# A change to a kernel

A Trainium2 kernel in Tile. Each change is traced through the code before it is run; then its result is given, and at the end why.

## The inputs

From the reference program:

~~~python
D_MODEL = 1024
BATCH = 1
SEQ = 256
DEPTH = 2
CHUNK = 64
Q_BLOCK = 128
ATTN_HEADS = 4
ATTN_WIDTH = D_MODEL // 2
ATTN_HEAD_DIM = ATTN_WIDTH // (2 * ATTN_HEADS)
POOL_WINDOWS = (2, 4, 8, 16)
POOL_GROUPS = len(POOL_WINDOWS)
POOL_WIDTH = D_MODEL // 4
POOL_GROUP_DIM = POOL_WIDTH // POOL_GROUPS
LRU_WIDTH = D_MODEL // 4
LRU_BLOCKS = 4
LRU_BLOCK_DIM = LRU_WIDTH // LRU_BLOCKS
LRU_C = 8.0
CONV_WIDTH = 4
MIX_WIDTH = ATTN_WIDTH + POOL_WIDTH + LRU_WIDTH
IN_WIDTH = 3 * ATTN_WIDTH + POOL_WIDTH + 2 * LRU_WIDTH
IN_SPLITS = (ATTN_WIDTH, 2 * ATTN_WIDTH, 3 * ATTN_WIDTH,
             3 * ATTN_WIDTH + POOL_WIDTH, 3 * ATTN_WIDTH + POOL_WIDTH + LRU_WIDTH)
D_FF = ((8 * D_MODEL // 3 + 127) // 128) * 128
N_EXPERTS = 8
TOP_K = 2
MOE_BLOCK = 256
LN_EPS = 1e-5
HEAD_NORM_EPS = 1e-5
kernel_name = 'hybrid_diffattn_pool_rglru_moe_deepnorm'
~~~

The reference program's inputs, by name, type and shape:

~~~text
x: float32 [1, 256, 1024]
w_in: float32 [2, 1024, 2304]
w_out: float32 [2, 1024, 1024]
attn_lambda: float32 [2, 4, 64]
attn_subln_g: float32 [2, 128]
pool_w: float32 [2, 4, 64, 64]
pool_scale: float32 [2, 256]
conv_w: float32 [2, 4, 256]
conv_b: float32 [2, 256]
lru_wa: float32 [2, 4, 64, 64]
lru_ba: float32 [2, 256]
lru_wi: float32 [2, 4, 64, 64]
lru_bi: float32 [2, 256]
lru_lambda: float32 [2, 256]
ln1_g: float32 [2, 1024]
ln1_b: float32 [2, 1024]
ln2_g: float32 [2, 1024]
ln2_b: float32 [2, 1024]
ffn_w_gate: float32 [1, 1024, 2816]
ffn_w_up: float32 [1, 1024, 2816]
ffn_w_down: float32 [1, 2816, 1024]
router_w: float32 [1, 1024, 8]
moe_w_gate: float32 [1, 8, 1024, 2816]
moe_w_up: float32 [1, 8, 1024, 2816]
moe_w_down: float32 [1, 8, 2816, 1024]
~~~

## The kernel

This version passes the check below.

~~~python
import math
from contextlib import ExitStack
import concourse.bass as bass
from concourse import mybir
from concourse._compat import with_exitstack
from concourse.masks import make_identity
F32 = mybir.dt.float32
F32R = mybir.dt.float32r
I32 = mybir.dt.int32
AF = mybir.ActivationFunctionType
ALU = mybir.AluOpType
AX = mybir.AxisListType
PSUM = bass.MemoryType.PSUM
P = 128
T = 256
NT = T // P
D = 1024
KD = D // P
DEPTH = 2
HEADS = 4
HD = 64
ATT = 512
LRU_C = 8.0
DFF = 2816
NE = 8
LN_EPS = 1e-5
HEAD_EPS = 1e-5
ALPHA = (2.0 * DEPTH) ** 0.25
NEG = -1.0e30
FC = 512
RAW_BUFS = 8
MORE_BUFS = 4
SPLIT_BUFS = 5
def bcast_rows(ap, offset, n):
    return bass.AP(tensor=ap.tensor, offset=ap.offset + offset, ap=[[0, P], [1, n]])
@with_exitstack
def trunk(ctx, tc, x, w_in, w_out, col_params, row_params, block_params,
          ln1_g, ln1_b, ln2_g, ln2_b, ffn_w_gate, ffn_w_up, ffn_w_down,
          router_w, moe_w_gate, moe_w_up, moe_w_down, out):
    nc = tc.nc
    vec, act, gp, pe = nc.vector, nc.scalar, nc.gpsimd, nc.tensor
    const = ctx.enter_context(tc.tile_pool(name="const", bufs=1))
    rawp = ctx.enter_context(tc.tile_pool(name="rawp", bufs=RAW_BUFS))
    hip = ctx.enter_context(tc.tile_pool(name="hip", bufs=SPLIT_BUFS))
    lop = ctx.enter_context(tc.tile_pool(name="lop", bufs=SPLIT_BUFS))
    dense = ctx.enter_context(ExitStack())
    mid = dense.enter_context(tc.tile_pool(name="mid", bufs=1))
    accp = dense.enter_context(tc.tile_pool(name="accp", bufs=4, space=PSUM))
    mmp = dense.enter_context(tc.tile_pool(name="mmp", bufs=3, space=PSUM))
    tpp = dense.enter_context(tc.tile_pool(name="tpp", bufs=1, space=PSUM))
    rings = [rawp] * RAW_BUFS
    taken = [0]
    def raw_tile(shape):
        pool = rings[taken[0] % len(rings)]
        taken[0] += 1
        raw = pool.tile(shape, F32, tag="raw", name="raw")
        return raw
    def weight(src, halves=False):
        _, na, nb = src.shape
        raw = raw_tile([P, na, nb])
        for s in (slice(0, na // 2), slice(na // 2, na)) if halves else (slice(0, na),):
            nc.sync.dma_start(raw[:, s, :], src[:, s, :])
        parts = []
        for a0 in range(0, na, na // 2):
            s = slice(a0, a0 + na // 2)
            hi = hip.tile([P, na // 2, nb], F32R, tag="hi", name="hi")
            act.copy(hi, raw[:, s, :])
            lo = lop.tile([P, na // 2, nb], F32R, tag="lo", name="lo")
            vec.tensor_sub(lo, raw[:, s, :], hi.bitcast(F32))
            parts += [(hi[:, i, :], lo[:, i, :]) for i in range(na // 2)]
        return parts
    def part(w, s):
        return w[0][:, s], w[1][:, s]
    def cols(w, c0, n):
        return w[:, c0:c0 + n].rearrange("(k p) n -> p k n", p=P)
    def rows(w, k0, n):
        return w[k0 * P:(k0 + n) * P, :].rearrange("(k p) n -> p k n", p=P)
    def split_to(hi, lo, src):
        act.copy(hi, src)
        vec.tensor_sub(lo, src, hi.bitcast(F32))
    def mm3(ps, lhs, rhs, first, last):
        (lh, ll), (rh, rl) = lhs, rhs
        pe.matmul(ps, lh, rh, start=first, stop=False)
        pe.matmul(ps, lh, rl, start=False, stop=False)
        pe.matmul(ps, ll, rh, start=False, stop=last)
    x_nat = const.tile([P, NT, D], F32, tag="x_nat", name="x_nat")
    ident = const.tile([P, P], F32, tag="ident", name="ident")
    make_identity(nc, ident)
    NPAR = 36
    base = {nm: 16 + 4 * i for i, nm in enumerate(("conv_b", "ba", "bi", "lam", "psc"))}
    par = mid.tile([P, NPAR], F32, tag="par", name="par")
    negl = mid.tile([P, DEPTH], F32, tag="negl", name="negl")
    clam = mid.tile([P, 4], F32, tag="clam", name="clam")
    gsub = mid.tile([P, DEPTH, P], F32, tag="gsub", name="gsub")
    rt_raw = const.tile([P, KD, NE], F32, tag="rt_raw", name="rt_raw")
    cnt = mid.tile([P, 2, T], F32, tag="cnt", name="cnt")
    bd = mid.tile([P, 3, DEPTH, 2, P], F32, tag="bd", name="bd")
    def pcol(nm, l, h):
        c = base[nm] + 2 * l + h
        return par[:, c:c + 1]
    def conv_col(l, j, h):
        c = (l * 4 + j) * 2 + h
        return par[:, c:c + 1]
    expo = const.tile([P, 8], F32, tag="expo", name="expo")
    gp.memset(expo, -0.5)
    def rsqrt(dst, src, scale, eps, n):
        gp.tensor_scalar(dst, src, float(scale), float(eps), op0=ALU.mult, op1=ALU.add)
        gp.tensor_tensor(dst, dst, expo[:, :n], op=ALU.pow)
    def layer_norm(ln, xs, dst, g_t, b_t, t):
        st = ln.tile([P, 2, 6], F32, tag="st", name="st", bufs=2)
        for n in range(2):
            vec.bn_stats(st[:, n, :], xs[:, n * 512:(n + 1) * 512])
        mv = ln.tile([P, 2], F32, tag="mv", name="mv", bufs=2)
        vec.bn_aggr(mv, st.rearrange("p a b -> p (a b)"))
        rs = ln.tile([P, 1], F32, tag="rs", name="rs", bufs=2)
        rsqrt(rs, mv[:, 1:2], 1.0, LN_EPS, 1)
        for n in range(2):
            s = slice(n * 512, (n + 1) * 512)
            vec.scalar_tensor_tensor(dst[:, s], xs[:, s], mv[:, 0:1], g_t[:, s], op0=ALU.subtract, op1=ALU.mult)
            vec.scalar_tensor_tensor(dst[:, s], dst[:, s], rs, b_t[:, s], op0=ALU.mult, op1=ALU.add)
    def transposed_split(tpp, src, hi, lo, t):
        for h in range(2):
            tp = tpp.tile([P, 4, P], F32, tag="tp", name="tp")
            for k in range(4):
                pe.transpose(tp[:, k, :], src[:, (4 * h + k) * P:(4 * h + k + 1) * P], ident)
            s = (slice(None), slice(4 * h, 4 * h + 4), slice(t * P, (t + 1) * P))
            split_to(hi[s], lo[s], tp)
    def gb(g, b, l):
        g_b = raw_tile([P, 2, D])
        nc.sync.dma_start(g_b[:, 0, :], bcast_rows(g, l * D, D))
        nc.sync.dma_start(g_b[:, 1, :], bcast_rows(b, l * D, D))
        return g_b[:, 0, :], g_b[:, 1, :]
    def new_xT():
        return (mid.tile([P, KD, T], F32R, tag="xh", name="xh"), mid.tile([P, KD, T], F32R, tag="xl", name="xl"))
    def project(src, c0):
        w = weight(cols(src, c0, 256))
        ps = mmp.tile([P, 2, T], F32, tag="mm", name="mm")
        for c in range(2):
            s = slice(c * P, (c + 1) * P)
            for k in range(KD):
                mm3(ps[:, c, :], part(w[k], s), (xT[0][:, k, :], xT[1][:, k, :]), k == 0, k == KD - 1)
        return ps
    def project_rows(ps, w, t):
        tok = slice(t * P, (t + 1) * P)
        for k in range(KD):
            mm3(ps, (xT[0][:, k, tok], xT[1][:, k, tok]), w[k], k == 0, k == KD - 1)
    def tmp(i, shape, name):
        tile = mid.tile(shape, F32, tag="t%d" % i, name=name)
        return tile
    few = mid.tile([P, 16], F32, tag="few", name="few")
    gp.iota(few, pattern=[[1, 16]], base=1, channel_multiplier=0, allow_small_or_imprecise_dtypes=True)
    vec.reciprocal(few, few)
    for g, w in enumerate((2, 4, 8, 16)):
        s = slice((g % 2) * 64, (g % 2) * 64 + 64)
        gp.memset(cnt[s, g // 2, :], 1.0 / w)
        gp.tensor_copy(cnt[s, g // 2, 0:w], few[s, 0:w])
    par_rows = mid.tile([NPAR, P], F32, tag="t2", name="par_rows")
    lv = mid.tile([P, DEPTH, 2, 2, HD], F32, tag="pT", name="lv")
    gp.memset(bd, 0.0)
    gp.dma_start(par_rows, col_params)
    def load_params():
        for j in range(2):
            s = slice(j * 64, (j + 1) * 64)
            nc.sync.dma_start(bd[s, :, :, :, s].rearrange("c n l h d -> c (n l h) d"),
                              block_params.rearrange("n l (h j) c d -> j c (n l h) d", j=2)[j])
        n = DEPTH * 4 * HD
        nc.sync.dma_start(lv.rearrange("p l a b d -> p (l a b d)"), bcast_rows(row_params, 0, n))
        nc.sync.dma_start(gsub.rearrange("p l d -> p (l d)"), bcast_rows(row_params, n, DEPTH * P))
        nc.sync.dma_start(rt_raw, router_w.rearrange("o (k p) e -> p (o k) e", p=P))
    def params():
        tp = tpp.tile([P, 4, P], F32, tag="tp", name="tp")
        pe.transpose(tp[:, 0, 0:NPAR], par_rows, ident[0:NPAR, 0:NPAR])
        vec.tensor_copy(par, tp[:, 0, 0:NPAR])
        lamc = par[:, base["lam"]:base["lam"] + 4]
        sp = {k: mid.tile([P, 4], F32, tag="sp" + k, name="sp" + k) for k in "atsqp"}
        act.activation(sp["a"], lamc, AF.Abs)
        act.activation(sp["t"], sp["a"], AF.Exp, scale=-1.0)
        vec.tensor_scalar_add(sp["s"], sp["t"], 2.0)
        vec.reciprocal(sp["s"], sp["s"])
        vec.tensor_mul(sp["s"], sp["s"], sp["t"])
        vec.tensor_mul(sp["q"], sp["s"], sp["s"])
        vec.tensor_scalar_mul(sp["p"], sp["q"], 1.0 / 17)
        for n in (15, 13, 11, 9, 7, 5, 3):
            vec.scalar_tensor_tensor(sp["p"], sp["p"], 1.0 / n, sp["q"], op0=ALU.add, op1=ALU.mult)
        vec.scalar_tensor_tensor(sp["p"], sp["p"], 1.0, sp["s"], op0=ALU.add, op1=ALU.mult)
        vec.tensor_scalar(sp["t"], lamc, -1.0, 0.0, op0=ALU.mult, op1=ALU.max)
        vec.scalar_tensor_tensor(sp["p"], sp["p"], 2.0, sp["t"], op0=ALU.mult, op1=ALU.add)
        vec.tensor_scalar_mul(clam, sp["p"], -LRU_C)
    def row_forms():
        lvp = mid.tile([P, DEPTH, 2, HD], F32, tag="lvp", name="lvp")
        vec.tensor_mul(lvp, lv[:, :, :, 0, :], lv[:, :, :, 1, :])
        lvs = mid.tile([P, DEPTH, 2], F32, tag="lvs", name="lvs")
        vec.reduce_sum(lvs, lvp, axis=AX.X)
        lve = mid.tile([P, DEPTH, 2], F32, tag="lve", name="lve")
        act.activation(lve, lvs, AF.Exp)
        for l in range(DEPTH):
            lam_init = 0.8 - 0.6 * math.exp(-0.3 * l)
            vec.scalar_tensor_tensor(negl[:, l:l + 1], lve[:, l, 1:2], -lam_init, lve[:, l, 0:1],
                                     op0=ALU.add, op1=ALU.subtract)
            vec.tensor_scalar_mul(gsub[:, l, :], gsub[:, l, :], 1.0 - lam_init)
    def mixer(l, mixT):
        v = mid.tile([P, NT, ATT], F32, tag="v", name="v")
        if l == 0:
            nc.sync.dma_start(x_nat[:, 0, :], x[0:P, :])
        w = [weight(cols(w_in[l], 2 * ATT, 256), l == 0)]
        if l == 0:
            nc.sync.dma_start(x_nat[:, 1, :], x[P:2 * P, :])
            for t in range(NT):
                transposed_split(tpp, x_nat[:, t, :], xT[0], xT[1], t)
        w += [weight(cols(w_in[l], 2 * ATT + 256, 256))]
        for t in range(NT):
            ps = mmp.tile([P, 2, 256], F32, tag="mm", name="mm")
            for c in range(2):
                project_rows(ps[:, c, :], w[c], t)
            act.copy(v[:, t, :], ps.rearrange("p a b -> p (a b)"))
            if l == 0 and t == 0:
                params()
        ps = project(w_in[l], 1792)
        xr = tmp(0, [P, 2, 3 + T], "xr")
        gp.memset(xr[:, :, 0:3], 0.0)
        act.copy(xr[:, :, 3:], ps)
        qT = mid.tile([P, HEADS, T], F32, tag="qT", name="qT")
        kT = mid.tile([P, HEADS, T], F32, tag="kT", name="kT")
        def qk(dst, c0, c):
            act.copy(dst[:, 2 * c:2 * c + 2, :], project(w_in[l], c0 + 256 * c))
        qk(qT, 0, 0)
        if l == 0:
            load_params()
        qk(kT, ATT, 0)
        if l == 0:
            row_forms()
        xc = tmp(1, [P, 2, T], "xc")
        for h in range(2):
            vec.tensor_scalar(xc[:, h, :], xr[:, h, 0:T], conv_col(l, 0, h), pcol("conv_b", l, h),
                              op0=ALU.mult, op1=ALU.add)
            for j in range(1, 4):
                vec.scalar_tensor_tensor(xc[:, h, :], xr[:, h, j:j + T], conv_col(l, j, h), xc[:, h, :],
                                         op0=ALU.mult, op1=ALU.add)
        gates = {}
        for n, nm, b in ((1, "wa", "ba"), (2, "wi", "bi")):
            pg = mmp.tile([P, 2, T], F32, tag="mm", name="mm")
            for h in range(2):
                pe.matmul(pg[:, h, :], bd[:, n, l, h, :], xc[:, h, :], start=True, stop=True)
            gt = tmp(n + 1, [P, 2, T], "gate_" + nm)
            for h in range(2):
                act.activation(gt[:, h, :], pg[:, h, :], AF.Sigmoid, bias=pcol(b, l, h))
            gates[nm] = gt
        av = tmp(4, [P, 2, T], "av")
        th = tmp(0, [P, 2, T], "th")
        for h in range(2):
            c_ = clam[:, 2 * l + h:2 * l + h + 1]
            act.activation(av[:, h, :], gates["wa"][:, h, :], AF.Exp, scale=c_)
            act.activation(th[:, h, :], gates["wa"][:, h, :], AF.Tanh, scale=c_)
        a2 = tmp(5, [P, 2, T], "a2")
        vec.tensor_mul(a2, av, av)
        vec.scalar_tensor_tensor(a2, a2, 1.0, th, op0=ALU.add, op1=ALU.mult)
        act.activation(a2, a2, AF.Sqrt, scale=-1.0)
        vec.tensor_mul(gates["wi"], gates["wi"], xc)
        vec.tensor_mul(a2, a2, gates["wi"])
        hs = tmp(2, [P, 2, T], "hs")
        for h in range(2):
            vec.tensor_tensor_scan(hs[:, h, :], av[:, h, :], a2[:, h, :], 0.0, op0=ALU.mult, op1=ALU.add)
        ps = project(w_in[l], 2048)
        xg = tmp(0, [P, 2, T], "xg")
        act.copy(xg, ps)
        gl = tmp(1, [P, 2, T], "gl")
        vec.tensor_mul(gl, xg, xg)
        vec.tensor_scalar(gl, gl, 0.044715, 1.0, op0=ALU.mult, op1=ALU.add)
        vec.tensor_mul(gl, gl, xg)
        act.activation(gl, gl, AF.Tanh, scale=math.sqrt(2.0 / math.pi))
        vec.scalar_tensor_tensor(gl, gl, 1.0, xg, op0=ALU.add, op1=ALU.mult)
        vec.scalar_tensor_tensor(gl, gl, 0.5, hs, op0=ALU.mult, op1=ALU.mult)
        split_to(mixT[0][:, 6:8, :], mixT[1][:, 6:8, :], gl)
        ps = project(w_in[l], 1536)
        PAD = 16
        L = PAD + T
        up = tmp(6, [P, 2, L], "up")
        gp.memset(up[:, :, 0:PAD], 0.0)
        act.copy(up[:, :, PAD:], ps)
        s2 = tmp(0, [P, 2, L], "s2")
        s4 = tmp(1, [P, 2, L], "s4")
        s8 = tmp(3, [P, L], "s8")
        s16 = tmp(4, [P, L], "s16")
        gp.tensor_add(s2[:, :, 1:L], up[:, :, 1:L], up[:, :, 0:L - 1])
        gp.tensor_add(s4[:, :, 3:L], s2[:, :, 3:L], s2[:, :, 1:L - 2])
        gp.tensor_add(s8[:, 7:L], s4[:, 1, 7:L], s4[:, 1, 3:L - 4])
        gp.tensor_add(s16[:, 15:L], s8[:, 15:L], s8[:, 7:L - 8])
        pm = tmp(5, [P, 2, T], "pm")
        vec.tensor_mul(pm[0:64, 0, :], s2[0:64, 0, PAD:], cnt[0:64, 0, :])
        vec.tensor_mul(pm[64:, 0, :], s4[64:, 0, PAD:], cnt[64:, 0, :])
        vec.tensor_mul(pm[0:64, 1, :], s8[0:64, PAD:], cnt[0:64, 1, :])
        vec.tensor_mul(pm[64:, 1, :], s16[64:, PAD:], cnt[64:, 1, :])
        vec.tensor_sub(pm, pm, up[:, :, PAD:])
        qk(qT, 0, 1)
        qk(kT, ATT, 1)
        pg = mmp.tile([P, 2, T], F32, tag="mm", name="mm")
        for h in range(2):
            pe.matmul(pg[:, h, :], bd[:, 0, l, h, :], pm[:, h, :], start=True, stop=True)
        for h in range(2):
            act.activation(mixT[0][:, 4 + h, :], pg[:, h, :], AF.Copy, scale=pcol("psc", l, h))
            vec.scalar_tensor_tensor(mixT[1][:, 4 + h, :], pg[:, h, :], pcol("psc", l, h),
                                     mixT[0][:, 4 + h, :].bitcast(F32), op0=ALU.mult, op1=ALU.subtract)
        probs = []
        for b in range(NT):
            ke = (b + 1) * P
            hpb = 512 // ke
            tok = slice(b * P, (b + 1) * P)
            sc = []
            for h0 in range(0, HEADS, hpb):
                for m in range(2):
                    pt = mmp.tile([P, hpb, ke], F32, tag="mm", name="sc")
                    r = slice(m * HD, (m + 1) * HD)
                    for j in range(hpb):
                        pe.matmul(pt[:, j, :], qT[r, h0 + j, tok], kT[r, h0 + j, 0:ke], start=True, stop=True)
                    sc.append((h0, m, pt))
            nm = mid.tile([P, 2, HEADS], F32, tag="nm", name="nm")
            rs = mid.tile([P, 2, HEADS], F32, tag="rs%d" % b, name="rs_")
            pr = mid.tile([P, 2, HEADS, ke], F32, tag="pr%d" % b, name="pr")
            for h0, m, pt in sc:
                hs_ = slice(h0, h0 + hpb)
                vec.memset(pt[0:64, :, ke - 64:ke], NEG)
                vec.tensor_reduce(nm[:, m, hs_], pt, axis=AX.X, op=ALU.max)
                vec.tensor_scalar_mul(nm[:, m, hs_], nm[:, m, hs_], -(HD ** -0.5))
                for j in range(hpb):
                    act.activation(pr[:, m, h0 + j, :], pt[:, j, :], AF.Exp, bias=nm[:, m, h0 + j:h0 + j + 1],
                                   scale=HD ** -0.5, accum_out=rs[:, m, h0 + j:h0 + j + 1])
            ratio = mid.tile([P, HEADS], F32, tag="ratio", name="ratio")
            vec.reciprocal(ratio, rs[:, 1, :])
            vec.scalar_tensor_tensor(ratio, ratio, negl[:, l:l + 1], rs[:, 0, :], op0=ALU.mult, op1=ALU.mult)
            vec.reciprocal(rs[:, 0, :], rs[:, 0, :])
            for h in range(HEADS):
                vec.scalar_tensor_tensor(pr[:, 0, h, :], pr[:, 1, h, :], ratio[:, h:h + 1], pr[:, 0, h, :],
                                         op0=ALU.mult, op1=ALU.add)
            probs.append((pr, rs))
        for b in range(NT):
            pr, rs = probs[b]
            tok = slice(b * P, (b + 1) * P)
            pT = mid.tile([P, NT, HEADS, P], F32, tag="pT", name="pT")
            for kt in range(b + 1):
                tp = tpp.tile([P, HEADS, P], F32, tag="tp", name="tp")
                for h in range(HEADS):
                    pe.transpose(tp[:, h, :], pr[:, 0, h, kt * P:(kt + 1) * P], ident)
                act.copy(pT[:, kt, :, :], tp)
            po = mmp.tile([P, HEADS, P], F32, tag="mm", name="mm")
            for h in range(HEADS):
                for kt in range(b + 1):
                    pe.matmul(po[:, h, :], pT[:, kt, h, :], v[:, kt, h * P:(h + 1) * P], start=(kt == 0), stop=(kt == b))
            yo = tmp(3 + b, [P, HEADS, P], "yo")
            sq = tmp(5, [P, P], "sq")
            ms = mid.tile([P, HEADS], F32, tag="ms", name="ms")
            for h in range(HEADS):
                act.activation(sq, po[:, h, :], AF.Square, scale=rs[:, 0, h:h + 1], accum_out=ms[:, h:h + 1])
            rr = mid.tile([P, HEADS], F32, tag="rr", name="rr")
            rsqrt(rr, ms, 1.0 / (2 * HD), HEAD_EPS, HEADS)
            vec.tensor_mul(rr, rr, rs[:, 0, :])
            for h in range(HEADS):
                vec.scalar_tensor_tensor(yo[:, h, :], po[:, h, :], rr[:, h:h + 1], gsub[:, l, :],
                                         op0=ALU.mult, op1=ALU.mult)
            tp = tpp.tile([P, HEADS, P], F32, tag="tp", name="tp")
            for h in range(HEADS):
                pe.transpose(tp[:, h, :], yo[:, h, :], ident)
            split_to(mixT[0][:, 0:4, tok], mixT[1][:, 0:4, tok], tp)
    def acc_banks():
        return [[accp.tile([P, 512], F32, tag="acc", name="acc") for n in range(2)] for t in range(NT)]
    def rows_times(pa, t, lhs, w, first, last):
        tok = slice(t * P, (t + 1) * P)
        for n in range(2):
            s = slice(n * 512, (n + 1) * 512)
            for k in range(2):
                mm3(pa[t][n], (lhs[0][:, k, tok], lhs[1][:, k, tok]), part(w[k], s), first and k == 0, last and k == 1)
    def residual_norm(pa, g_t, b_t, xs, t):
        for n in range(2):
            s = slice(n * 512, (n + 1) * 512)
            vec.scalar_tensor_tensor(xs[:, t, s], x_nat[:, t, s], ALPHA, pa[t][n], op0=ALU.mult, op1=ALU.add)
        layer_norm(const, xs[:, t, :], x_nat[:, t, :], g_t, b_t, t)
    def out_proj(l, mixT, then):
        pa = acc_banks()
        xs = mid.tile([P, NT, D], F32, tag="pr1", name="xs")
        blocks = (6, 4, 0, 2)
        lhs = lambda k0: [m[:, k0:k0 + 2, :] for m in mixT]
        w = weight(rows(w_out[l], blocks[0], 2))
        for t in range(NT):
            rows_times(pa, t, lhs(blocks[0]), w, True, False)
        g_t, b_t = gb(ln1_g, ln1_b, l)
        ws = [weight(rows(w_out[l], k0, 2)) for k0 in blocks[1:]]
        for t in range(NT):
            for k0, w in zip(blocks[1:], ws):
                rows_times(pa, t, lhs(k0), w, False, k0 == blocks[-1])
            residual_norm(pa, g_t, b_t, xs, t)
            then(t)
    def dense_ffn(then):
        NCH = DFF // 256
        hTs = {}
        def hT_tile(j):
            ht = mid.tile([P, 2, 2, T], F32R, tag=("qT", "kT", "v", "pT")[j % 4], name="hT")
            hTs[j] = (ht[:, 0, :, :], ht[:, 1, :, :])
            return hTs[j]
        def up_part(j):
            pg = project(ffn_w_gate[0], 256 * j)
            sg = tmp(j % 2, [P, 2, T], "sg")
            act.activation(sg, pg, AF.Silu)
            pu = project(ffn_w_up[0], 256 * j)
            vec.tensor_mul(sg, pu, sg)
            split_to(*hT_tile(j), sg)
        def rows_part():
            piece = lambda i: (ffn_w_gate, ffn_w_up)[i % 2][0]
            ws = [weight(cols(piece(i), 256 * (i // 2), 256)) for i in range(3)]
            ps = {}
            for t in range(NT):
                for j in range(2):
                    ps[t, j] = mmp.tile([P, 2, 256], F32, tag="mm", name="mm")
                for i in range(3):
                    project_rows(ps[t, i // 2][:, i % 2, :], ws[i], t)
                rows_h(t, 0, ps[t, 0])
            w = weight(cols(piece(3), 256, 256))
            for t in range(NT):
                project_rows(ps[t, 1][:, 1, :], w, t)
                rows_h(t, 1, ps[t, 1])
        def rows_h(t, j, ps):
            hT = hT_tile(j) if t == 0 else hTs[j]
            sg = tmp(2 + 2 * j + t, [P, 2, P], "sg")
            act.activation(sg, ps[:, 0, :].rearrange("p (a b) -> p a b", a=2), AF.Silu)
            vec.tensor_mul(sg, ps[:, 1, :].rearrange("p (a b) -> p a b", a=2), sg)
            tp = tpp.tile([P, 2, P], F32, tag="tp", name="tp")
            for k in range(2):
                pe.transpose(tp[:, k, :], sg[:, k, :], ident)
            tok = slice(t * P, (t + 1) * P)
            split_to(hT[0][:, :, tok], hT[1][:, :, tok], tp)
        rows_part()
        pa = acc_banks()
        for j in range(2, NCH):
            up_part(j)
            if j < NCH - 1:
                w = weight(rows(ffn_w_down[0], 2 * (j - 2), 2))
                for t in range(NT):
                    rows_times(pa, t, hTs[j - 2], w, j == 2, False)
        g_t, b_t = gb(ln2_g, ln2_b, 0)
        xs = mid.tile([P, NT, D], F32, tag="pr1", name="xs")
        js = range(NCH - 3, NCH)
        ws = [weight(rows(ffn_w_down[0], 2 * j, 2)) for j in js]
        for t in range(NT):
            for j, w in zip(js, ws):
                rows_times(pa, t, hTs[j], w, False, j == NCH - 1)
            residual_norm(pa, g_t, b_t, xs, t)
            then(t)
    def turn_x(t):
        transposed_split(tpp, x_nat[:, t, :], xT[0], xT[1], t)
    def mix_tile():
        return (mid.tile([P, KD, T], F32R, tag="mixh", name="mixh"), mid.tile([P, KD, T], F32R, tag="mixl", name="mixl"))
    xT = new_xT()
    mixT = mix_tile()
    mixer(0, mixT)
    xT = new_xT()
    out_proj(0, mixT, turn_x)
    xT_next = []
    def turn_next(t):
        if t == 0:
            xT_next.extend(new_xT())
        transposed_split(tpp, x_nat[:, t, :], *xT_next, t)
    dense_ffn(turn_next)
    xT = tuple(xT_next)
    mixT = mix_tile()
    mixer(1, mixT)
    R = lambda nm, shape, dt=F32: mid.tile(shape, dt, tag="r_" + nm, name="r_" + nm)
    ltri = R("ltri", [P, NE, NE])
    gp.memset(ltri, 1.0)
    gp.affine_select(ltri, ltri, pattern=[[1, NE], [-1, NE]], compare_op=ALU.is_gt, fill=0.0, base=0, channel_multiplier=0)
    before = R("before", [P, P])
    gp.memset(before, 1.0)
    gp.affine_select(before, before, pattern=[[1, P]], compare_op=ALU.is_gt, fill=0.0, base=0, channel_multiplier=-1)
    ones = R("ones", [P, P])
    gp.memset(ones, 1.0)
    lg = R("lg", [P, NT, NE])
    sel = R("sel", [P, NT, NE])
    place = const.tile([P, NT, NE], F32, tag="place", name="place")
    pp = []
    def route(t):
        xr_ = mid.tile([P, KD, P], F32, tag=("xh", "xl")[t], name="xr_")
        for h in range(2):
            tp = tpp.tile([P, 4, P], F32, tag="tp", name="tp")
            for k in range(4):
                pe.transpose(tp[:, k, :], x_nat[:, t, (4 * h + k) * P:(4 * h + k + 1) * P], ident)
            act.copy(xr_[:, 4 * h:4 * h + 4, :], tp)
        pl = mmp.tile([P, NE], F32, tag="mm", name="mm")
        for k in range(KD):
            pe.matmul(pl, xr_[:, k, :], rt_raw[:, k, :], start=(k == 0), stop=(k == KD - 1))
        vec.tensor_copy(lg[:, t, :], pl)
        le = lg[:, t, :, None].to_broadcast([P, NE, NE])
        lj = lg[:, t, None, :].to_broadcast([P, NE, NE])
        c1 = R("c1", [P, NE, NE])
        c2 = R("c2", [P, NE, NE])
        rank = R("rank", [P, NE])
        vec.tensor_tensor(c1, lj, le, op=ALU.is_gt)
        vec.tensor_tensor(c2, lj, le, op=ALU.is_equal)
        vec.tensor_mul(c2, c2, ltri)
        vec.tensor_add(c1, c1, c2)
        vec.reduce_sum(rank, c1, axis=AX.X)
        vec.tensor_scalar(sel[:, t, :], rank, 2.0, None, op0=ALU.is_lt)
        p_ = mmp.tile([P, NE], F32, tag="mm", name="mm")
        if t > 0:
            pe.matmul(p_, ones, sel[:, 0, :], start=True, stop=False)
        pe.matmul(p_, before, sel[:, t, :], start=(t == 0), stop=True)
        vec.scalar_tensor_tensor(place[:, t, :], p_, 1.0, sel[:, t, :], op0=ALU.add, op1=ALU.mult)
    out_proj(1, mixT, route)
    pc = mmp.tile([P, NE], F32, tag="mm", name="mm")
    for t in range(NT):
        pe.matmul(pc, ones, sel[:, t, :], start=(t == 0), stop=(t == NT - 1))
    count = const.tile([P, NE + 1], I32, tag="count", name="count")
    vec.tensor_copy(count[:, 0:NE], pc)
    cmax = R("cmax", [P, 1])
    vec.tensor_reduce(cmax, pc, axis=AX.X, op=ALU.max)
    vec.tensor_copy(count[:, NE:NE + 1], cmax)
    gate = const.tile([P, NT, NE], F32, tag="gate", name="gate")
    nmx = R("nmx", [P, NT])
    vec.tensor_reduce(nmx, lg, axis=AX.X, op=ALU.max, negate=True)
    for t in range(NT):
        act.activation(gate[:, t, :], lg[:, t, :], AF.Exp, bias=nmx[:, t:t + 1])
    vec.tensor_mul(gate, gate, sel)
    den = R("den", [P, NT])
    vec.reduce_sum(den, gate, axis=AX.X)
    vec.reciprocal(den, den)
    vec.tensor_mul(gate, gate, den[:, :, None].to_broadcast([P, NT, NE]))
    dense.close()
    moe = ctx.enter_context(ExitStack())
    psA = moe.enter_context(tc.tile_pool(name="psA", bufs=4, space=PSUM))
    psB = moe.enter_context(tc.tile_pool(name="psB", bufs=2, space=PSUM))
    psC = moe.enter_context(tc.tile_pool(name="psC", bufs=1, space=PSUM))
    psD = moe.enter_context(tc.tile_pool(name="psD", bufs=1, space=PSUM))
    more = moe.enter_context(tc.tile_pool(name="more", bufs=MORE_BUFS))
    rings += [more] * MORE_BUFS
    taken[0] = 0
    mo = moe.enter_context(tc.tile_pool(name="mo", bufs=1))
    slots = mo.tile([P, P], F32, tag="slots", name="slots")
    gp.iota(slots, pattern=[[1, P]], base=1, channel_multiplier=0, allow_small_or_imprecise_dtypes=True)
    xn = (mo.tile([P, NT, D], F32R, tag="xnh", name="xnh"), mo.tile([P, NT, D], F32R, tag="xnl", name="xnl"))
    for t in range(NT):
        split_to(xn[0][:, t, :], xn[1][:, t, :], x_nat[:, t, :])
    acc = x_nat
    act.activation(acc, x_nat, AF.Copy, scale=ALPHA)
    def places(place_cols):
        O = mo.tile([P, NT, 2, P], F32R, tag="O", name="O", bufs=2)
        OT = mo.tile([P, 2, NT, P], F32R, tag="OT", name="OT", bufs=2)
        tp = psC.tile([P, 2, NT, P], F32, tag="tp", name="tp")
        for j in range(2):
            for t in range(NT):
                vec.tensor_scalar(O[:, t, j, :], slots, place_cols[:, t, j:j + 1], None, op0=ALU.is_equal)
                pe.transpose(tp[:, j, t, :], O[:, t, j, :].bitcast(F32), ident)
        act.copy(OT, tp)
        return O, OT
    def gather(O):
        xg = (mo.tile([P, KD, 2, P], F32R, tag="xgh", name="xgh"), mo.tile([P, KD, 2, P], F32R, tag="xgl", name="xgl"))
        for k in range(0, KD, 2):
            for i in range(2):
                ps = psD.tile([P, 2, 2, P], F32, tag="sg", name="ps_g")
                for j in range(2):
                    for t in range(NT):
                        pe.matmul(ps[:, j, :, :], xn[i][:, t, (k + j) * P:(k + j + 1) * P], O[:, t, :, :],
                                  start=(t == 0), stop=(t == NT - 1))
                act.copy(xg[i][:, k:k + 2, :, :], ps)
        return xg
    chunks = [(f, min(FC, DFF - f)) for f in range(0, DFF, FC)]
    def expert_weights(e):
        return [w[0][bass.ds(e, 1), :, :].rearrange("e a b -> (e a) b") for w in (moe_w_gate, moe_w_up, moe_w_down)]
    def up_part(ws, xg, j, f, n, between=None):
        pg = psA.tile([P, FC], F32, tag="gu", name="pg")
        pu = psA.tile([P, FC], F32, tag="gu", name="pu")
        kn = 2048 // n
        for k0 in range(0, KD, kn):
            if k0 + kn == KD and between is not None:
                between()
            wg = weight(cols(ws[0][k0 * P:(k0 + kn) * P, :], f, n))
            wu = weight(cols(ws[1][k0 * P:(k0 + kn) * P, :], f, n))
            for k in range(kn):
                first, last = k0 + k == 0, k0 + k == KD - 1
                xh, xl = xg[0][:, k0 + k, j, :], xg[1][:, k0 + k, j, :]
                pe.matmul(pg[:, :n], xh, wg[k][0], start=first, stop=False)
                pe.matmul(pg[:, :n], xh, wg[k][1], start=False, stop=False)
                pe.matmul(pu[:, :n], xh, wu[k][0], start=first, stop=False)
                pe.matmul(pu[:, :n], xh, wu[k][1], start=False, stop=False)
                pe.matmul(pg[:, :n], xl, wg[k][0], start=False, stop=last)
                pe.matmul(pu[:, :n], xl, wu[k][0], start=False, stop=last)
        sg = mo.tile([P, FC], F32, tag="sg", name="sg", bufs=2)
        act.activation(sg[:, :n], pg[:, :n], AF.Silu)
        vec.tensor_mul(sg[:, :n], pu[:, :n], sg[:, :n])
        return sg
    def turn(f, n, hh):
        nk = n // P
        tp = psC.tile([P, 4, P], F32, tag="tp", name="tp_h")
        for k in range(nk):
            pe.transpose(tp[:, k, :], hh[:, k * P:(k + 1) * P], ident)
        hT = (mo.tile([P, 4, P], F32R, tag="hTh", name="hTh", bufs=2),
              mo.tile([P, 4, P], F32R, tag="hTl", name="hTl", bufs=2))
        split_to(hT[0][:, :nk, :], hT[1][:, :nk, :], tp[:, :nk, :])
        return hT
    def down_part(ws, py, f, n, hT):
        nk = n // P
        for k0 in range(0, nk, 2):
            w = weight(rows(ws[2], f // P + k0, 2))
            for k in range(2):
                first, last = f + k0 + k == 0, f + (k0 + k + 1) * P == DFF
                for nn in range(2):
                    s = slice(nn * 512, (nn + 1) * 512)
                    mm3(py[nn], (hT[0][:, k0 + k, :], hT[1][:, k0 + k, :]), part(w[k], s), first, last)
    def y_banks():
        return [psB.tile([P, 512], F32, tag="y", name="py") for n in range(2)]
    def combine(onehot, gate_cols, py):
        yh = mo.tile([P, D], F32R, tag="yh", name="yh")
        yl = mo.tile([P, D], F32R, tag="yl", name="yl")
        for n in range(2):
            s = slice(n * 512, (n + 1) * 512)
            split_to(yh[:, s], yl[:, s], py[n])
        for t in range(NT):
            for n in range(2):
                s = slice(n * 512, (n + 1) * 512)
                ps = psD.tile([P, 512], F32, tag="sg", name="ps_c")
                pe.matmul(ps, onehot[:, t, :], yh[:, s], start=True, stop=False)
                pe.matmul(ps, onehot[:, t, :], yl[:, s], start=False, stop=True)
                vec.scalar_tensor_tensor(acc[:, t, s], ps, gate_cols[:, t, :], acc[:, t, s], op0=ALU.mult, op1=ALU.add)
    pairs = {}
    def pair(e):
        if e % 2 == 0 and e < NE:
            O, OT = places(place[:, :, e:e + 2])
            pairs[e // 2] = gather(O), OT
    pair(0)
    steps = [(e, f, n) for e in range(NE) for f, n in chunks]
    prev = None
    turned = []
    for step in steps + [None]:
        now = prev
        between = lambda: turned.append(turn(*now[1:]))
        if step is not None:
            e, f, n = step
            hh = up_part(expert_weights(e), pairs[e // 2][0], e % 2, f, n, between if now else None)
            prev = (e, f, n, hh)
            if f + n == DFF:
                pair(e + 1)
        else:
            between()
        if now is not None:
            e1, f1, n1, _ = now
            if f1 == 0:
                py = y_banks()
            down_part(expert_weights(e1), py, f1, n1, turned.pop())
            if f1 + n1 == DFF:
                combine(pairs[e1 // 2][1][:, e1 % 2, :, :], gate[:, :, e1:e1 + 1], py)
    most = nc.values_load(count[0:1, NE:NE + 1], min_val=0, max_val=T)
    with tc.If(most > P):
        vec.tensor_scalar_add(slots, slots, float(P))
        with tc.For_i(0, NE, 1) as e:
            pg_e = mo.tile([P, 2, NT, 2], F32, tag="pg_e", name="pg_e")
            for j in range(2):
                vec.tensor_copy(pg_e[:, 0, :, j:j + 1], place[:, :, bass.ds(e, 1)])
                vec.tensor_copy(pg_e[:, 1, :, j:j + 1], gate[:, :, bass.ds(e, 1)])
            O, OT = places(pg_e[:, 0, :, :])
            xg = gather(O)
            ws = expert_weights(e)
            py = y_banks()
            for f, n in chunks:
                down_part(ws, py, f, n, turn(f, n, up_part(ws, xg, 0, f, n)))
            combine(OT[:, 0, :, :], pg_e[:, 1, :, 0:1], py)
    g_t, b_t = gb(ln2_g, ln2_b, 1)
    for t in range(NT):
        layer_norm(const, acc[:, t, :], acc[:, t, :], g_t, b_t, t)
        nc.sync.dma_start(out[t * P:(t + 1) * P, :], acc[:, t, :])
_INS = ['x', 'w_in', 'w_out', 'col_params', 'row_params', 'block_params', 'ln1_g', 'ln1_b', 'ln2_g', 'ln2_b',
        'ffn_w_gate', 'ffn_w_up', 'ffn_w_down', 'router_w', 'moe_w_gate', 'moe_w_up', 'moe_w_down']
def kernel(**inputs):
    import numpy as _np
    import concourse.bacc as _bacc
    import concourse.tile as _tile
    from concourse.bass_utils import run_bass_kernel_spmd as _run
    nc = _bacc.Bacc("TRN2", target_bir_lowering=False, num_devices=1)
    inputs = {k: _np.asarray(v) for k, v in inputs.items()}
    inputs['col_params'] = _np.concatenate([inputs[k].reshape(-1, P) for k in (
        'conv_w', 'conv_b', 'lru_ba', 'lru_bi', 'lru_lambda', 'pool_scale')])
    inputs['row_params'] = _np.concatenate([inputs[k].reshape(-1) for k in ('attn_lambda', 'attn_subln_g')])
    inputs['block_params'] = _np.stack([inputs[k] for k in ('pool_w', 'lru_wa', 'lru_wi')])
    arrays, args = {}, []
    for name in _INS:
        a = _np.ascontiguousarray(inputs[name])
        arrays[f"in_{name}_dram"] = a
        h = nc.dram_tensor(f"in_{name}_dram", a.shape, mybir.dt.from_np(a.dtype), kind="ExternalInput").ap()
        args.append(h.rearrange("b s d -> (b s) d") if name == 'x' else h)
    o = nc.dram_tensor("out_0_dram", (1, T, D), F32, kind="ExternalOutput").ap()
    args.append(o.rearrange("b s d -> (b s) d"))
    with _tile.TileContext(nc) as tc:
        trunk(tc, *args)
    r = _run(nc, [arrays], core_ids=[0])
    return r.results[0]["out_0_dram"]
~~~

## The check

Each version is built for the chip and then run in the instruction-level simulator with its race detector on. The run must end, and the outputs must be finite and agree with the reference within bounds. A version can fail by a data race, a semaphore race, a deadlock, NaN or inf, wrong values, a read of memory that it has not written, or a refusal by the build. The simulator fills memory that was never written with NaN and refuses most reads of bytes that still belong to an earlier tile. Tile gives a tile its slot at its first write; tiles of one tag take their slots in the order in which the code first writes them, while other ready work may be reordered; a deadlock over slots is found when the kernel is built.

## Change 1, to the kernel above

~~~diff
--- before.py
+++ after.py
@@ -271,35 +271,8 @@
         vec.scalar_tensor_tensor(gl, gl, 1.0, xg, op0=ALU.add, op1=ALU.mult)
         vec.scalar_tensor_tensor(gl, gl, 0.5, hs, op0=ALU.mult, op1=ALU.mult)
         split_to(mixT[0][:, 6:8, :], mixT[1][:, 6:8, :], gl)
-        ps = project(w_in[l], 1536)
-        PAD = 16
-        L = PAD + T
-        up = tmp(6, [P, 2, L], "up")
-        gp.memset(up[:, :, 0:PAD], 0.0)
-        act.copy(up[:, :, PAD:], ps)
-        s2 = tmp(0, [P, 2, L], "s2")
-        s4 = tmp(1, [P, 2, L], "s4")
-        s8 = tmp(3, [P, L], "s8")
-        s16 = tmp(4, [P, L], "s16")
-        gp.tensor_add(s2[:, :, 1:L], up[:, :, 1:L], up[:, :, 0:L - 1])
-        gp.tensor_add(s4[:, :, 3:L], s2[:, :, 3:L], s2[:, :, 1:L - 2])
-        gp.tensor_add(s8[:, 7:L], s4[:, 1, 7:L], s4[:, 1, 3:L - 4])
-        gp.tensor_add(s16[:, 15:L], s8[:, 15:L], s8[:, 7:L - 8])
-        pm = tmp(5, [P, 2, T], "pm")
-        vec.tensor_mul(pm[0:64, 0, :], s2[0:64, 0, PAD:], cnt[0:64, 0, :])
-        vec.tensor_mul(pm[64:, 0, :], s4[64:, 0, PAD:], cnt[64:, 0, :])
-        vec.tensor_mul(pm[0:64, 1, :], s8[0:64, PAD:], cnt[0:64, 1, :])
-        vec.tensor_mul(pm[64:, 1, :], s16[64:, PAD:], cnt[64:, 1, :])
-        vec.tensor_sub(pm, pm, up[:, :, PAD:])
         qk(qT, 0, 1)
         qk(kT, ATT, 1)
-        pg = mmp.tile([P, 2, T], F32, tag="mm", name="mm")
-        for h in range(2):
-            pe.matmul(pg[:, h, :], bd[:, 0, l, h, :], pm[:, h, :], start=True, stop=True)
-        for h in range(2):
-            act.activation(mixT[0][:, 4 + h, :], pg[:, h, :], AF.Copy, scale=pcol("psc", l, h))
-            vec.scalar_tensor_tensor(mixT[1][:, 4 + h, :], pg[:, h, :], pcol("psc", l, h),
-                                     mixT[0][:, 4 + h, :].bitcast(F32), op0=ALU.mult, op1=ALU.subtract)
         probs = []
         for b in range(NT):
             ke = (b + 1) * P
@@ -332,6 +305,26 @@
                 vec.scalar_tensor_tensor(pr[:, 0, h, :], pr[:, 1, h, :], ratio[:, h:h + 1], pr[:, 0, h, :],
                                          op0=ALU.mult, op1=ALU.add)
             probs.append((pr, rs))
+        ps = project(w_in[l], 1536)
+        PAD = 16
+        L = PAD + T
+        up = tmp(6, [P, 2, L], "up")
+        gp.memset(up[:, :, 0:PAD], 0.0)
+        act.copy(up[:, :, PAD:], ps)
+        s2 = tmp(0, [P, 2, L], "s2")
+        s4 = tmp(1, [P, 2, L], "s4")
+        s8 = tmp(3, [P, L], "s8")
+        s16 = tmp(4, [P, L], "s16")
+        gp.tensor_add(s2[:, :, 1:L], up[:, :, 1:L], up[:, :, 0:L - 1])
+        gp.tensor_add(s4[:, :, 3:L], s2[:, :, 3:L], s2[:, :, 1:L - 2])
+        gp.tensor_add(s8[:, 7:L], s4[:, 1, 7:L], s4[:, 1, 3:L - 4])
+        gp.tensor_add(s16[:, 15:L], s8[:, 15:L], s8[:, 7:L - 8])
+        pm = tmp(5, [P, 2, T], "pm")
+        vec.tensor_mul(pm[0:64, 0, :], s2[0:64, 0, PAD:], cnt[0:64, 0, :])
+        vec.tensor_mul(pm[64:, 0, :], s4[64:, 0, PAD:], cnt[64:, 0, :])
+        vec.tensor_mul(pm[0:64, 1, :], s8[0:64, PAD:], cnt[0:64, 1, :])
+        vec.tensor_mul(pm[64:, 1, :], s16[64:, PAD:], cnt[64:, 1, :])
+        vec.tensor_sub(pm, pm, up[:, :, PAD:])
         for b in range(NT):
             pr, rs = probs[b]
             tok = slice(b * P, (b + 1) * P)
@@ -360,6 +353,13 @@
             for h in range(HEADS):
                 pe.transpose(tp[:, h, :], yo[:, h, :], ident)
             split_to(mixT[0][:, 0:4, tok], mixT[1][:, 0:4, tok], tp)
+        pg = mmp.tile([P, 2, T], F32, tag="mm", name="mm")
+        for h in range(2):
+            pe.matmul(pg[:, h, :], bd[:, 0, l, h, :], pm[:, h, :], start=True, stop=True)
+        for h in range(2):
+            act.activation(mixT[0][:, 4 + h, :], pg[:, h, :], AF.Copy, scale=pcol("psc", l, h))
+            vec.scalar_tensor_tensor(mixT[1][:, 4 + h, :], pg[:, h, :], pcol("psc", l, h),
+                                     mixT[0][:, 4 + h, :].bitcast(F32), op0=ALU.mult, op1=ALU.subtract)
     def acc_banks():
         return [[accp.tile([P, 512], F32, tag="acc", name="acc") for n in range(2)] for t in range(NT)]
     def rows_times(pa, t, lhs, w, first, last):
@@ -376,7 +376,7 @@
     def out_proj(l, mixT, then):
         pa = acc_banks()
         xs = mid.tile([P, NT, D], F32, tag="pr1", name="xs")
-        blocks = (6, 4, 0, 2)
+        blocks = (6, 0, 2, 4)
         lhs = lambda k0: [m[:, k0:k0 + 2, :] for m in mixT]
         w = weight(rows(w_out[l], blocks[0], 2))
         for t in range(NT):
~~~

### Trace

1. The hunks, in order.
   - Hunk 1 removes the pooling chain (`up`, `s2`, `s4`, `s8`, `s16`, `pm`; tags t6, t0, t1, t3, t4, t5) and the `pg` tail (tag "mm"; writes `mixT[..][:, 4:6, :]`) from before the scores.
   - Hunk 2 puts the chain after the score loop and before the `po` loop.
   - Hunk 3 puts the `pg` tail after the `po` loop.
   - Hunk 4 changes `blocks` to `(6, 0, 2, 4)`.

2. Moved chain, operands. `up` is written by `gp.memset` on columns 0:16 and by `act.copy` on 16:272, before any add. `s2` is written from 1, `s4` from 3, `s8` from 7, `s16` from 15. The multiplies read from PAD = 16, so every byte read has a writer. The GpSimd adds touch SBUF only, and `ps` in PSUM is read by ScalarE. These operands are legal.

3. Does the chain find its slots? t0 was held by `xg` and t1 by `gl`; both are last read at or before `split_to(..., gl)`. t3 held `gate_wi`, t4 `av`, t5 `a2`; all their readers stand before the chain. In "mm" the projection follows the two b=0 score tiles and the four b=1 ones. With 3 buffers, the fourth b=1 tile waits for the first, whose readers (memset, reduce, Exp) need only that tile and free SBUF. This part progresses.

4. New stretch of life: `pm` now lives from the chain to the `pe.matmul(pg[:, h, :], bd[:, 0, l, h, :], pm[:, h, :], ...)` after the loop. Which tile of tag t5 is written in between? `sq = tmp(5, [P, P], "sq")`, inside the `po` loop. `mid` has bufs=1, so t5 is one slot. The tile order in t5 is `a2`, `pm`, `sq` (b=0), `sq` (b=1). `sq` at b=0 gets the slot only once `pm` is released, which depends on all of its accessors, the two `pg` matmuls included.

5. Can the `pg` matmuls be pulled ahead of the loop, since ready work may be reordered? Their operands `bd` and `pm` are ready. `pg`, however, is a tile of tag "mm", and its first write must follow those of `po` (b=0) and `po` (b=1), which come earlier in the code. There are 3 buffers, so room alone does not block it; order does.

6. Can `po` (b=1) be first written before `sq` (b=0)? It reads `pT` of b=1. `pT` is one slot, freed by the `po` (b=0) matmuls, which do not need `sq`. Filling it reads `tp` of b=1, kt=0. Tag "tp" sits in `tpp` with bufs=1, and its tiles in code order are: probabilities b=0 kt=0; the `yo` transpose b=0; probabilities b=1 kt=0; b=1 kt=1; the `yo` transpose b=1. The b=1 probabilities therefore follow the `yo` transpose of b=0.

7. What does the `yo` transpose of b=0 need? It reads `yo`, scaled by `rr`. `rr` comes from `ms`, which `act.activation(sq, po[:, h, :], AF.Square, ..., accum_out=ms[:, h:h + 1])` writes. That is the instruction that writes `sq`.

8. The ring closes at layer 0: `sq`(0) → release of `pm` → `pg` matmuls → first write of `po`(1) → `pT`(1) → `tp`(b=1, kt=0) → `yo` transpose of b=0 → `yo`(0) → `rr`, `ms` → `sq`(0). Every link is a data dependency or a slot order, so no priority choice avoids it. Before the change, `pg` stood ahead of all `po` tiles, and `pm` was released before `sq`.

9. Do yo's tags add another hold? `yo` uses t3 and t4, held by `s8` and `s16`. Their last readers are the `pm` multiplies, which precede the loop and need nothing from it. No extra link.

10. Hunk 4: `rows_times` for block 6 opens with `first` True. The remaining blocks 0, 2, 4 each run once, and `k0 == blocks[-1]` puts `stop` on block 4. `weight(rows(w_out[l], k0, 2))` and `lhs(k0)` share `k0`, so rows and channels match. All eight k tiles are still summed, only in another order.

11. Weighing. The changed block order is harmless, and the chain's new place holds by itself. The long life of `pm` across `sq` in the single t5 slot forms a cycle that is certain on every schedule and is met while slots are assigned, before any instruction runs. The forecast is a deadlock reported by the build in `mixer(0, mixT)`.

Verdict before the run: it deadlocks (chance of passing: 3 in 100).

### Result

The version deadlocked.

~~~text
DeadlockException: Deadlock detected!
Tile hi_1025 (needed by I-1026, InstTensorCopy from kernel.py::67) is waiting for a slot of tag 'hi' (without tag= or offset=, a tile's tag is its name) of pool 'hip' (bufs=5); all of that tag's slots are held by hi_1001, hi_1005, hi_1011, hi_1015, hi_1021.
Tile sq_883 (needed by I-885, InstActivation from kernel.py::345) is waiting for a slot of tag 't5' of pool 'mid' (bufs=1); all of that tag's slots are held by pm_864.
Tile raw_1555 (needed by I-1556, InstDMACopy from kernel.py::62) is waiting for a slot of tag 'raw' (without tag= or offset=, a tile's tag is its name) of pool 'rawp' (bufs=8); all of that tag's slots are held by raw_1019, raw_1157, raw_1167, raw_1177, raw_1352, raw_1431, raw_1492, raw_996.
If the tiles on a line above must be live at the same time, raise bufs= for their tag or give some of them another tag.
  line 686, in kernel: with _tile.TileContext(nc) as tc:
~~~

## Trying a fix

Steps 4 to 8 already found this: `sq_883` waits for the single t5 slot of `mid`, held by `pm_864`. The `hi_1025` and `raw_1555` waits are likely downstream. `sq` needs a slot free before the loop; t2's last tile, `hs`, is consumed by `gl`.

~~~diff
--- before.py
+++ after.py
@@ -340,5 +340,5 @@
                     pe.matmul(po[:, h, :], pT[:, kt, h, :], v[:, kt, h * P:(h + 1) * P], start=(kt == 0), stop=(kt == b))
             yo = tmp(3 + b, [P, HEADS, P], "yo")
-            sq = tmp(5, [P, P], "sq")
+            sq = tmp(2, [P, P], "sq")
             ms = mid.tile([P, HEADS], F32, tag="ms", name="ms")
             for h in range(HEADS):
~~~

Tag t2 holds `hs` until the last `gl` operation, which needs nothing from the attention loop, so `sq` can start and `pm` can wait in t5 for its matmuls. The 512 bytes fit the 2 KiB slot, so the SBUF total stays. The next t2 tiles come after both `sq` tiles. Remaining risks are the three `out_proj` weights over five `hi` buffers, where block 0 must finish both token tiles, and altered rounding near a routing tie; both look small. Chance of passing: 91 in 100.

The patched version passed the check.

The run confirms that with `sq` in t2 the build finishes ordering and the results hold in the simulator; the patched version was not run on a chip. The patch cures the fault: the moved chain, the late `pg` matmuls and `blocks = (6, 0, 2, 4)` all stay. `sq` now waits for `hs`, which is read before the loop. The code shows no second place to mend.

## Why change 1 failed

The rule comes from the check's terms and from `bufs=1` on `mid`: a tag with one buffer frees its slot only after the last access to its tile, and tiles of one tag are first written in code order. A late reader therefore holds back every later tile of the tag. Before the change the `pg` matmuls stood ahead of every `po`, so `pm` was released before `sq` needed the slot.

On a chip. The build stops while the instructions are being ordered, so no program exists and nothing reaches a chip.

The trace in hindsight. The forecast of a deadlock was right. Step 4 decided it by finding `sq` next after `pm` in the one slot of t5, and steps 5 to 8 showed why the `pg` matmuls cannot go early. The patched version keeps the moved chain, `yo` in t3 and t4, and `blocks = (6, 0, 2, 4)`, and its pass agrees with steps 3, 9 and 10. The trace did not foresee the reported waits on `hi` and `raw`, which likely follow from the ring.

To carry over. When a reader of a single-buffered tile is moved behind a loop, list the tiles of the same tag that the loop writes, then check whether the moved reader's operands or its own output tag put it behind work that needs one of them.
